# Row staging for the h store and the starting sums: five in-place row slots, starting sums stored from the GpSimd queue, gather and scatter order in the block loop

A Trainium2 kernel in raw Bass, reviewed for correctness before it was run.

## The reference

~~~python
import jax, jax.numpy as jnp
from jax import lax
import numpy as np
D_MODEL = 1024
BATCH = 1
SEQ = 512
DEPTH = 1
DEC_BATCH = 8
DEC_SEQ = 1
PAST_LEN = 4096
PAGE_SIZE = 128
D_POOL = D_MODEL // 2
D_RNN = D_MODEL - D_POOL
POOL_WINDOWS = (2, 4, 8, 16)
N_POOL_GROUPS = len(POOL_WINDOWS)
POOL_GROUP = D_POOL // N_POOL_GROUPS
POOL_BUF = max(POOL_WINDOWS) - 1
RNN_HEADS = 8
RNN_HEAD_DIM = D_RNN // RNN_HEADS
CONV_WIDTH = 4
LRU_C = 8.0
D_IN = D_POOL + 2 * D_RNN
N_MEM = 256
XA_HEADS = 4
XA_HEAD_DIM = D_MODEL // XA_HEADS
N_EXPERTS = 64
TOP_K = 8
N_EXPERT_GROUPS = 8
TOPK_GROUPS = 4
D_EXPERT = D_MODEL // 4
D_SHARED = D_EXPERT
ROUTED_SCALE = 2.5
MOE_BLOCK = 128
EPS = 1e-6
kernel_name = 'hybrid_pool_rglru_moe_step'
def rms_norm(x, g):
    xf = x.astype(jnp.float32)
    y = xf * lax.rsqrt(jnp.mean(xf * xf, axis=-1, keepdims=True) + EPS)
    return (y * g.astype(jnp.float32)).astype(x.dtype)
def multiscale_pool(u, prev, pos0, w_grp, scale):
    B, S, _ = u.shape
    ext = jnp.concatenate([prev.astype(u.dtype), u], axis=1)
    extf = ext.astype(jnp.float32)
    cs = jnp.concatenate([jnp.zeros((B, 1, D_POOL), jnp.float32), jnp.cumsum(extf, axis=1)], axis=1)
    pos = pos0 + jnp.arange(S)
    hi = cs[:, POOL_BUF + 1:]
    means = []
    for g, w in enumerate(POOL_WINDOWS):
        sl = slice(g * POOL_GROUP, (g + 1) * POOL_GROUP)
        lo = cs[:, POOL_BUF + 1 - w: POOL_BUF + 1 - w + S, sl]
        cnt = jnp.minimum(w, pos + 1).astype(jnp.float32)[None, :, None]
        means.append((hi[..., sl] - lo) / cnt)
    mean = jnp.stack(means, axis=2)
    d = mean - u.astype(jnp.float32).reshape(B, S, N_POOL_GROUPS, POOL_GROUP)
    y = jnp.einsum('bsgc,gcd->bsgd', d, w_grp.astype(jnp.float32)).reshape(B, S, D_POOL)
    y = y * scale.astype(jnp.float32)
    return y.astype(u.dtype), ext[:, -POOL_BUF:]
def causal_conv(u, prev, w, b):
    S = u.shape[1]
    ext = jnp.concatenate([prev.astype(u.dtype), u], axis=1)
    y = b + sum(ext[:, k:k + S] * w[k] for k in range(CONV_WIDTH))
    return y, ext[:, -(CONV_WIDTH - 1):]
def block_diag(x, w, b):
    B, S, _ = x.shape
    y = jnp.einsum('bshi,hij->bshj', x.reshape(B, S, RNN_HEADS, RNN_HEAD_DIM), w.astype(x.dtype))
    return y.reshape(B, S, D_RNN) + b.astype(x.dtype)
def rg_lru(x, h0, pos0, wa, ba, wx, bx, lam):
    B, S, _ = x.shape
    xf = x.astype(jnp.float32)
    r = jax.nn.sigmoid(block_diag(xf, wa, ba))
    i = jax.nn.sigmoid(block_diag(xf, wx, bx))
    log_a = -LRU_C * r * jax.nn.softplus(-lam.astype(jnp.float32))
    a = jnp.exp(log_a)
    mult = jnp.sqrt(-jnp.expm1(2.0 * log_a))
    pos = pos0 + jnp.arange(S)
    mult = jnp.where((pos == 0)[None, :, None], 1.0, mult)
    bt = mult * i * xf
    def step(h, ab):
        a_t, b_t = ab
        h = a_t * h + b_t
        return h, h
    hT, hs = lax.scan(step, h0.astype(jnp.float32), (a.swapaxes(0, 1), bt.swapaxes(0, 1)))
    return hs.swapaxes(0, 1).astype(x.dtype), hT.astype(h0.dtype)
def mixing(x, pool_prev, conv_prev, h0, pos0, g, w_in, pool_w, pool_scale, conv_w, conv_b,
           wa, ba, wx, bx, lam, g_pool, g_rnn, w_out):
    h = rms_norm(x, g)
    z = h @ w_in
    u_pool = z[..., :D_POOL]
    u_rnn = z[..., D_POOL:D_POOL + D_RNN]
    u_gate = z[..., D_POOL + D_RNN:]
    y_pool, pool_state = multiscale_pool(u_pool, pool_prev, pos0, pool_w, pool_scale)
    c, conv_state = causal_conv(u_rnn, conv_prev, conv_w, conv_b)
    hs, hT = rg_lru(c, h0, pos0, wa, ba, wx, bx, lam)
    y_rnn = hs * jax.nn.gelu(u_gate)
    merged = jnp.concatenate([rms_norm(y_pool, g_pool), rms_norm(y_rnn, g_rnn)], axis=-1)
    return merged @ w_out, pool_state, conv_state, hT
def memory_kv(mem, g, wk, wv):
    m = rms_norm(mem, g)
    B, M, _ = m.shape
    k = (m @ wk).reshape(B, M, XA_HEADS, XA_HEAD_DIM)
    v = (m @ wv).reshape(B, M, XA_HEADS, XA_HEAD_DIM)
    return k, v
def cross_attention(x, k, v, g, wq, wo):
    B, S, _ = x.shape
    h = rms_norm(x, g)
    q = (h @ wq).reshape(B, S, XA_HEADS, XA_HEAD_DIM)
    s = jnp.einsum('bshd,bmhd->bhsm', q.astype(jnp.float32), k.astype(jnp.float32)) * (XA_HEAD_DIM ** -0.5)
    p = jax.nn.softmax(s, axis=-1)
    o = jnp.einsum('bhsm,bmhd->bshd', p, v.astype(jnp.float32)).reshape(B, S, D_MODEL)
    return o.astype(x.dtype) @ wo
def route(h, w_r, bias):
    T = h.shape[0]
    scores = jax.nn.sigmoid(h.astype(jnp.float32) @ w_r.astype(jnp.float32))
    biased = scores + bias.astype(jnp.float32)
    grp = biased.reshape(T, N_EXPERT_GROUPS, N_EXPERTS // N_EXPERT_GROUPS)
    grp_score = lax.top_k(grp, 2)[0].sum(-1)
    _, gidx = lax.top_k(grp_score, TOPK_GROUPS)
    gmask = jnp.any(gidx[..., None] == jnp.arange(N_EXPERT_GROUPS), axis=-2)
    emask = jnp.repeat(gmask, N_EXPERTS // N_EXPERT_GROUPS, axis=1)
    masked = jnp.where(emask, biased, -jnp.inf)
    _, eidx = lax.top_k(masked, TOP_K)
    w = jnp.take_along_axis(scores, eidx, axis=-1)
    w = w / jnp.sum(w, axis=-1, keepdims=True) * ROUTED_SCALE
    return eidx, w
def routed_experts(h, eidx, gw, w_gate, w_up, w_down):
    T, D = h.shape
    A = T * TOP_K
    flat_e = eidx.reshape(-1)
    flat_tok = jnp.arange(A, dtype=jnp.int32) // TOP_K
    flat_w = gw.reshape(-1)
    order = jnp.argsort(flat_e)
    se, st, sw = flat_e[order], flat_tok[order], flat_w[order]
    counts = jnp.bincount(flat_e, length=N_EXPERTS)
    padded = (counts + MOE_BLOCK - 1) // MOE_BLOCK * MOE_BLOCK
    pad_end = jnp.cumsum(padded)
    pad_start = pad_end - padded
    start = jnp.cumsum(counts) - counts
    dest = pad_start[se] + jnp.arange(A) - start[se]
    n_blocks = -(-A // MOE_BLOCK) + N_EXPERTS
    cap = n_blocks * MOE_BLOCK
    tok_buf = jnp.full((cap,), T, jnp.int32).at[dest].set(st)
    w_buf = jnp.zeros((cap,), jnp.float32).at[dest].set(sw)
    blk_exp = jnp.minimum(jnp.searchsorted(pad_end, jnp.arange(n_blocks) * MOE_BLOCK, side='right'), N_EXPERTS - 1)
    h_pad = jnp.concatenate([h, jnp.zeros((1, D), h.dtype)], axis=0)
    def body(acc, blk):
        tok, wt, e = blk
        xb = h_pad[tok]
        a = jax.nn.silu(xb @ w_gate[e]) * (xb @ w_up[e])
        yb = (a @ w_down[e]).astype(jnp.float32) * wt[:, None]
        return acc.at[tok].add(yb), None
    acc, _ = lax.scan(body, jnp.zeros((T + 1, D), jnp.float32),
                      (tok_buf.reshape(n_blocks, MOE_BLOCK), w_buf.reshape(n_blocks, MOE_BLOCK), blk_exp))
    return acc[:T].astype(h.dtype)
def moe_ffn(x, g, w_r, bias, w_gate, w_up, w_down, s_gate, s_up, s_down):
    B, S, D = x.shape
    h = rms_norm(x, g).reshape(B * S, D)
    eidx, gw = route(h, w_r, bias)
    y = routed_experts(h, eidx, gw, w_gate, w_up, w_down)
    y = y + (jax.nn.silu(h @ s_gate) * (h @ s_up)) @ s_down
    return y.reshape(B, S, D)
def setup_inputs(seed: int = 0) -> dict:
    key = jax.random.key(seed)
    ks = iter(jax.random.split(key, 48))
    f32 = jnp.float32
    def nrm(shape, scale):
        return jax.random.normal(next(ks), shape, f32) * scale
    def gain(shape):
        return 1.0 + 0.05 * jax.random.normal(next(ks), shape, f32)
    L = DEPTH
    a0 = jax.random.uniform(next(ks), (L, D_RNN), f32, minval=0.9, maxval=0.999)
    return {
        'x_prompt': nrm((BATCH, SEQ, D_MODEL), 1.0),
        'x_sample': nrm((DEC_BATCH, DEC_SEQ, D_MODEL), 1.0),
        'state_pool': nrm((L, DEC_BATCH, POOL_BUF, D_POOL), 1.0),
        'state_conv': nrm((L, DEC_BATCH, CONV_WIDTH - 1, D_RNN), 1.0),
        'state_h': nrm((L, DEC_BATCH, D_RNN), 1.0),
        'cache_mem_k': nrm((L, DEC_BATCH, N_MEM, XA_HEADS, XA_HEAD_DIM), 1.0),
        'cache_mem_v': nrm((L, DEC_BATCH, N_MEM, XA_HEADS, XA_HEAD_DIM), 1.0),
        'mem_prompt': nrm((BATCH, N_MEM, D_MODEL), 1.0),
        'norm_mix': gain((L, D_MODEL)),
        'w_in': nrm((L, D_MODEL, D_IN), D_MODEL ** -0.5),
        'pool_w': nrm((L, N_POOL_GROUPS, POOL_GROUP, POOL_GROUP), POOL_GROUP ** -0.5),
        'pool_scale': gain((L, D_POOL)),
        'conv_w': nrm((L, CONV_WIDTH, D_RNN), 0.5),
        'conv_b': nrm((L, D_RNN), 0.02),
        'gate_a_w': nrm((L, RNN_HEADS, RNN_HEAD_DIM, RNN_HEAD_DIM), RNN_HEAD_DIM ** -0.5),
        'gate_a_b': nrm((L, D_RNN), 0.02),
        'gate_x_w': nrm((L, RNN_HEADS, RNN_HEAD_DIM, RNN_HEAD_DIM), RNN_HEAD_DIM ** -0.5),
        'gate_x_b': nrm((L, D_RNN), 0.02),
        'lru_lambda': jnp.log(a0) - jnp.log1p(-a0),
        'norm_pool_out': gain((L, D_POOL)),
        'norm_rnn_out': gain((L, D_RNN)),
        'w_out': nrm((L, D_MODEL, D_MODEL), D_MODEL ** -0.5),
        'norm_xattn': gain((L, D_MODEL)),
        'norm_mem': gain((L, D_MODEL)),
        'xa_wq': nrm((L, D_MODEL, D_MODEL), D_MODEL ** -0.5),
        'xa_wk': nrm((L, D_MODEL, D_MODEL), D_MODEL ** -0.5),
        'xa_wv': nrm((L, D_MODEL, D_MODEL), D_MODEL ** -0.5),
        'xa_wo': nrm((L, D_MODEL, D_MODEL), D_MODEL ** -0.5),
        'norm_ffn': gain((L, D_MODEL)),
        'router_w': nrm((L, D_MODEL, N_EXPERTS), D_MODEL ** -0.5),
        'router_bias': nrm((L, N_EXPERTS), 0.01),
        'exp_w_gate': nrm((L, N_EXPERTS, D_MODEL, D_EXPERT), D_MODEL ** -0.5),
        'exp_w_up': nrm((L, N_EXPERTS, D_MODEL, D_EXPERT), D_MODEL ** -0.5),
        'exp_w_down': nrm((L, N_EXPERTS, D_EXPERT, D_MODEL), D_EXPERT ** -0.5),
        'sh_w_gate': nrm((L, D_MODEL, D_SHARED), D_MODEL ** -0.5),
        'sh_w_up': nrm((L, D_MODEL, D_SHARED), D_MODEL ** -0.5),
        'sh_w_down': nrm((L, D_SHARED, D_MODEL), D_SHARED ** -0.5),
        'norm_final': gain((D_MODEL,)),
    }
def reference(x_prompt, x_sample, state_pool, state_conv, state_h, cache_mem_k, cache_mem_v, mem_prompt,
              norm_mix, w_in, pool_w, pool_scale, conv_w, conv_b, gate_a_w, gate_a_b, gate_x_w, gate_x_b,
              lru_lambda, norm_pool_out, norm_rnn_out, w_out, norm_xattn, norm_mem, xa_wq, xa_wk, xa_wv, xa_wo,
              norm_ffn, router_w, router_bias, exp_w_gate, exp_w_up, exp_w_down, sh_w_gate, sh_w_up, sh_w_down,
              norm_final):
    xp, xs = x_prompt, x_sample
    Bp = xp.shape[0]
    zero_pool = jnp.zeros((Bp, POOL_BUF, D_POOL), xp.dtype)
    zero_conv = jnp.zeros((Bp, CONV_WIDTH - 1, D_RNN), xp.dtype)
    zero_h = jnp.zeros((Bp, D_RNN), xp.dtype)
    pool_p, conv_p, h_p, mk_p, mv_p = [], [], [], [], []
    pool_s, conv_s, h_s = [], [], []
    for l in range(DEPTH):
        mix_w = (norm_mix[l], w_in[l], pool_w[l], pool_scale[l], conv_w[l], conv_b[l], gate_a_w[l], gate_a_b[l],
                 gate_x_w[l], gate_x_b[l], lru_lambda[l], norm_pool_out[l], norm_rnn_out[l], w_out[l])
        moe_w = (norm_ffn[l], router_w[l], router_bias[l], exp_w_gate[l], exp_w_up[l], exp_w_down[l],
                 sh_w_gate[l], sh_w_up[l], sh_w_down[l])
        d, ps, cs, hT = mixing(xp, zero_pool, zero_conv, zero_h, 0, *mix_w)
        xp = xp + d
        mk, mv = memory_kv(mem_prompt, norm_mem[l], xa_wk[l], xa_wv[l])
        xp = xp + cross_attention(xp, mk, mv, norm_xattn[l], xa_wq[l], xa_wo[l])
        xp = xp + moe_ffn(xp, *moe_w)
        pool_p.append(ps); conv_p.append(cs); h_p.append(hT); mk_p.append(mk); mv_p.append(mv)
        d, ps, cs, hT = mixing(xs, state_pool[l], state_conv[l], state_h[l], PAST_LEN, *mix_w)
        xs = xs + d
        xs = xs + cross_attention(xs, cache_mem_k[l], cache_mem_v[l], norm_xattn[l], xa_wq[l], xa_wo[l])
        xs = xs + moe_ffn(xs, *moe_w)
        pool_s.append(ps); conv_s.append(cs); h_s.append(hT)
    y_prompt = rms_norm(xp, norm_final)
    y_sample = rms_norm(xs, norm_final)
    return (y_prompt, y_sample,
            jnp.stack(pool_p), jnp.stack(conv_p), jnp.stack(h_p), jnp.stack(mk_p), jnp.stack(mv_p),
            jnp.stack(pool_s), jnp.stack(conv_s), jnp.stack(h_s))
_drawn_inputs = setup_inputs
def setup_inputs(seed=0):
    import zlib
    import numpy as np
    out = dict(_drawn_inputs(seed))
    spreads = {}
    factors = {}
    for name, (base, spread) in spreads.items():
        noise = np.random.default_rng([zlib.crc32(name.encode()), seed]).standard_normal(out[name].shape)
        drawn = base * np.exp(spread * noise) if base else spread * noise
        out[name] = __import__('jax').numpy.asarray(drawn.astype(out[name].dtype))
    for name, factor in factors.items():
        out[name] = (out[name] * factor).astype(out[name].dtype)
    return out
~~~

## The kernel before

This version passed the check below.

Parts that the change does not touch are left out, as marked.

~~~python
from contextlib import ExitStack
import concourse.bass as bass
from concourse import mybir
F32, I32, U32 = mybir.dt.float32, mybir.dt.int32, mybir.dt.uint32
ACT, ALU, AX = mybir.ActivationFunctionType, mybir.AluOpType, mybir.AxisListType
P = 128
D = 1024
KD = D // P
SEQ, DEC = 512, 8
NT = SEQ + DEC
HALF = NT // 2
TT = SEQ // P
TILES = [(t * P, P) for t in range(TT)] + [(SEQ, DEC)]
NTT = len(TILES)
DP = D // 2
KP = DP // P
WINDOWS = (2, 4, 8, 16)
PBUF, CBUF = 15, 3
NMEM, MT = 256, 2
HEADS, HD = 4, 256
NE, NG, EG, TOPG = 64, 8, 8, 4
FE, KF = 256, 2
EPS = 1e-6
SCALE = HD ** -0.5
LRU_C = 8.0
ROUTED = 2.5
FAR = 1024
RING = 3
MAXB = P
ROWS = [("norm_mix", 8), ("norm_xattn", 8), ("norm_mem", 8), ("norm_ffn", 8), ("pool_scale", 4), ("conv_w", 16),
        ("conv_b", 4), ("gate_a_b", 4), ("gate_x_b", 4), ("lru_lambda", 4), ("norm_pool_out", 4), ("norm_rnn_out", 4)]
COL, NROWS = {}, 0
# ... lines 33 to 42 left out
class Products:
    def __init__(self, order, made, taken):
        self.names = [n for n, _ in order]
        self.no = {n: j for j, n in enumerate(self.names)}
        self.by = [e for _, e in order]
        self.made, self.taken = made, taken
        self.at = [self.by[:j + 1].count(e) for j, e in enumerate(self.by)]
        self.began, self.sent = 0, dict.fromkeys(taken, 0)
    def begin(self, pe, name):
# ... lines 52 to 73 left out
def product_order():
# ... lines 75 to 95 left out
    o += [("rt", "act")]
    o += [(("hR", t), "act") for t in range(NTT)]
    for m in range(KF):
        o += [(("sg", m), "act"), (("su", m), "dve")]
    o += [("pos", "dve"), ("tab", "dve")]
    for t in range(NTT):
        o += [(("xR", t), "act"), (("sd", t), "dve")]
    return o
def trunk(nc, x_prompt, x_sample, state_pool, state_conv, state_h, cache_mem_k, cache_mem_v, mem_prompt, norm_mix,
# ... lines 105 to 107 left out
          y_prompt, y_sample, new_pool_p, new_conv_p, new_h_p, new_k, new_v, new_pool_s, new_conv_s, new_h_s,
          h_rows, acc_rows, q_rows):
    with ExitStack() as ctx:
        def sb(name, shape, dt=F32):
            return ctx.enter_context(nc.sbuf_tensor(name, shape, dt))
        def sem(name):
            return ctx.enter_context(nc.semaphore(name))
# ... lines 115 to 171 left out
        KT = view(regA, 0, KD, NMEM)
        mT = view(regA, 2048, KD, NMEM)
        Kt, Vt = view(regA, 4096, MT, D), view(regA, 6144, MT, D)
        qT = view(regL, 0, KD, NT)
        PT = view(regL, 4160, 2, MT, SEQ)
        kc = view(regL, 6208, 2, MT, D)
        vspare = [view(regL, 10304, MT, D), view(regL, 12352, MT, D)]
        qb = view(regA, 8192, 2, D)
        pr = view(regA, 10240, 4, NMEM)
        sS = view(regA, 11264, MT, DEC * HEADS)
        pSm = view(regA, 11328, NMEM)
        pST = view(regA, 11584, MT, DEC * HEADS)
        qsr = view(regB, 0, D)
        oT = hT
        vc = [view(regC, 2048 * j, MT, D) for j in range(4)] + vspare + [kc[:, 0], kc[:, 1]]
        sgw, suw = view(regC, 0, KD, FE), view(regC, 2048, KD, FE)
        sdw = view(regC, 4096, KF, D)
        rw = view(regC, 6144, KD, NE)
        sco = view(regC, 6656, NTT, NE)
        bia = view(regC, 6976, NTT, NE)
        rbias = view(regC, 7296, NE)
        msk = view(regC, 7360, NTT, NE)
        gwt = view(regC, 7680, NTT, NE)
        rows = view(regL, 0, 3, D)
        accw = view(regL, 3072, 2, D)
        sA = view(regL, 5120, KF, NT)
        m8 = view(regL, 6160, NTT, NG * 8)
        gs = view(regL, 6480, NTT, NG)
        g8 = view(regL, 6520, NTT, 8)
        gi = view(regL, 6560, NTT, 8)
        gif = view(regL, 6600, NTT, 8)
        gmk = view(regL, 6640, NTT, NG)
        geq = view(regL, 6680, NTT, NG)
        pen = view(regL, 6720, NTT, NG)
        top = view(regL, 6760, NTT, 8)
        mrep = view(regL, 6800, NTT, NE)
        wsu = view(regL, 7120, NTT)
        valid = view(regL, 7125, NTT)
        iot8 = view(regL, 7130, NG)
        low = view(regL, 7140, P)
        slot = view(regL, 7268, NTT, NE)
        nblk, bend, bbase = view(regL, 7588, NE), view(regL, 7652, NE), view(regL, 7716, NE)
        iotp = view(regL, 7780, 1)
        ebc = view(regL, 7781, 2)
        j3 = view(regL, 7784, 48)
        cmp = view(regL, 7832, NE)
        iots = view(regL, 7896, P)
        NI = view(regL, 8024, 8)
        ET = view(regL, 8032, P)
# ... lines 221 to 232 left out
        WG = [view(regA, 0, 2, KD * FE), view(regA, 6144, 2, KD * FE), view(regB, 0, 2, KD * FE)]
        WD = [view(regA, 4096, KF, D), view(regA, 10240, KF, D), view(regB, 4096, KF, D)]
# ... lines 235 to 237 left out
        pair = [ctx.enter_context(nc.psum_tensor(f"pair{j}", [P, 2, 512], F32)) for j in range(3)]
        pS = ctx.enter_context(nc.psum_tensor("pS", [P, 2, 512], F32))
        made, act_took, dve_took = sem("made"), sem("act_took"), sem("dve_took")
        J = Products(product_order(), made, {"act": act_took, "dve": dve_took})
        x_in, rows_in, states_in, mem_in = sem("x_in"), sem("rows_in"), sem("states_in"), sem("mem_in")
        win_in = [sem(f"win_in{j}") for j in range(3)]
        wk_in, wv_in, bd_in, plw_in = sem("wk_in"), sem("wv_in"), sem("bd_in"), sem("plw_in")
        wout_in, wq_in, wo_in, sh_in, rw_in = sem("wout_in"), sem("wq_in"), sem("wo_in"), sem("sh_in"), sem("rw_in")
        consts, bd_zero = sem("consts"), sem("bd_zero")
        dve_step, act_step, pool_step = sem("dve_step"), sem("act_step"), sem("pool_step")
        squares, ss_done, root, inverse, normed = sem("squares"), sem("ss_done"), sem("root"), sem("inverse"), sem("normed")
        mem_scaled, mem_ss, mem_inv = sem("mem_scaled"), sem("mem_ss"), sem("mem_inv")
        conv_done, lru_a, lru_s, lru_m2, lru_m, y_rnn, padded = (
            sem(s) for s in ("conv_done", "lru_a", "lru_s", "lru_m2", "lru_m", "y_rnn", "padded"))
        sp_ready, pooled, d_ready = sem("sp_ready"), sem("pooled"), sem("d_ready")
        stored = sem("stored")
        q_stored, qb_in, qb_used = sem("q_stored"), [sem("qb_in0"), sem("qb_in1")], sem("qb_used")
        kc_in, v_in = [sem("kc_in0"), sem("kc_in1")], [sem(f"v_in{j}") for j in range(3)]
        att_max, att_exp, att_norm = sem("att_max"), sem("att_exp"), sem("att_norm")
        s_max, s_exp, s_norm, s_score = sem("s_max"), sem("s_exp"), sem("s_norm"), sem("s_score")
        silu_done, gated, routed = sem("silu_done"), sem("gated"), sem("routed")
        h_stored, sums_begun = [sem(f"h_stored{j}") for j in range(3)], [sem(f"sums_begun{j}") for j in range(2)]
        acc_ready, sums_landed, rows_left, clear = sem("acc_ready"), sem("sums_landed"), sem("rows_left"), sem("clear")
        masked, row_table = sem("masked"), sem("row_table")
        wg_in, wd_in = [sem(f"wg_in{j}") for j in range(RING)], [sem(f"wd_in{j}") for j in range(RING)]
        onehot, counted, slots_made, idx_ready = sem("onehot"), sem("counted"), sem("slots_made"), sem("idx_ready")
        sp_in, sp_exp, tab_ready = sem("sp_in"), sem("sp_exp"), sem("tab_ready")
        gath_in = [sem(f"gath_in{j}") for j in range(RING)]
        turned, turned_a, turned_d, gu_made, silu_b, act_b = (sem(s) for s in ("turned", "turned_a", "turned_d", "gu_made", "silu_b", "act_b"))
        at_made, at_taken, down_made, down_a, down_d, sidx_ready = (
            sem(s) for s in ("at_made", "at_taken", "down_made", "down_a", "down_d", "sidx_ready"))
        sco_ones = sem("sco_ones")
        fin_in, fin_ss, fin_root, fin_inv, fin_y, fin_g = (sem(s) for s in ("fin_in", "fin_ss", "fin_root", "fin_inv", "fin_y", "fin_g"))
        block = ctx.enter_context(nc.Block())
        halves = lambda v: v.rearrange("p (h n) -> p h n", h=2)
        def turns(eng):
            return eng.value_load(NI[0:1, 0:1].bitcast(I32), min_val=1, max_val=40)
        @block.sync
        def _(sp):
            xp = x_prompt.rearrange("o (t p) d -> p (o t) d", p=P)
            for t in range(TT):
                sp.dma_start(xraw[:, t, :], xp[:, t, :]).then_inc(x_in, 16)
            sp.dma_start(xraw[0:DEC, TT, :], x_sample.rearrange("b o d -> b (o d)")).then_inc(x_in, 16)
# ... lines 281 to 291 left out
            win = w_in.rearrange("o (k p) n -> p (o k) n", p=P)
            for j, c in enumerate((1, 2, 0)):
                sp.dma_start(w_in_v[:, :, c * DP:(c + 1) * DP], win[:, :, c * DP:(c + 1) * DP]).then_inc(win_in[j], 16)
                if j == 0:
                    sp.wait_ge(bd_zero, 1)
                    for s, src in enumerate((gate_a_w, gate_x_w)):
                        for half in range(2):
                            lo = half * 64
# ... lines 300 to 335 left out
            sp.wait_ge(q_stored, 16)
            sp.wait_ge(stored, 16 * 10)
            for b in range(DEC):
                if b >= 2:
                    sp.wait_ge(qb_used, b - 1)
                    sp.dma_start(kc[:, b % 2], ck[:, b]).then_inc(kc_in[b % 2], 16)
                sp.dma_start(qb[:, b % 2, :], q_rows[b, :].partition_broadcast(P)).then_inc(qb_in[b % 2], 16)
                if b == 0:
                    sp.dma_start(view(regB, 0, KD, D), xa_wo.rearrange("o (k p) n -> p (o k) n", p=P)).then_inc(wo_in, 16)
            sp.wait_ge(qb_used, DEC)
            for b in (6, 7):
                sp.dma_start(vc[b], cv[:, b]).then_inc(v_in[2], 16)
            sp.wait_ge(made, J.no["oS"] + 1)
            sp.dma_start(rw, router_w.rearrange("o (k p) e -> p (o k) e", p=P)).then_inc(rw_in, 16)
            sp.dma_start(rbias, router_bias[0].partition_broadcast(P)).then_inc(rw_in, 16)
            sp.dma_start(sgw, sh_w_gate.rearrange("o (k p) f -> p (o k) f", p=P)).then_inc(sh_in, 16)
            sp.dma_start(suw, sh_w_up.rearrange("o (k p) f -> p (o k) f", p=P)).then_inc(sh_in, 16)
            sp.dma_start(sdw, sh_w_down.rearrange("o (k p) d -> p (o k) d", p=P)).then_inc(sh_in, 16)
            for t, (t0, n) in enumerate(TILES):
                J.wait_taken(sp, ("hR", t))
                sp.dma_start(h_rows[t0:t0 + n, :], rows[0:n, t % 3, :]).then_inc(h_stored[t % 3], 16)
            sp.wait_ge(row_table, 1)
            sp.wait_ge(made, J.no[("x2", KD - 1)] + 1)
            n_turns = turns(sp)
            eg = exp_w_gate.rearrange("o e (p k) f -> (o e) p (k f)", p=P)
            eu = exp_w_up.rearrange("o e (p k) f -> (o e) p (k f)", p=P)
            ed = exp_w_down.rearrange("o e (p k) d -> (o e) p k d", p=P)
            def load(r, e, b):
                sp.wait_ge(gu_made, b + 1)
                sp.dma_start(WG[r][:, 0:1, :], eg[bass.ds(e, 1)].rearrange("e p n -> p e n")).then_inc(wg_in[r], 16)
                sp.dma_start(WG[r][:, 1:2, :], eu[bass.ds(e, 1)].rearrange("e p n -> p e n")).then_inc(wg_in[r], 16)
                sp.wait_ge(down_made, b + 1)
                sp.dma_start(WD[r][:, :, :], ed[bass.ds(e, 1)].rearrange("e p k d -> p (e k) d")).then_inc(wd_in[r], 16)
            e0 = sp.value_load(ET[0:1, 0:1].bitcast(I32), min_val=0, max_val=NE - 1)
            load(0, e0, 0)
            with sp.Fori(0, n_turns) as i:
                for j in range(RING):
                    e = sp.value_load(ET[0:1, bass.ds(i * RING + (j + 1), 1)].bitcast(I32), min_val=0, max_val=NE - 1)
                    load((j + 1) % RING, e, i * RING + (j + 1))
            sp.wait_ge(sums_landed, n_turns * (RING * 16) + 16)
            sp.dma_start(gfin, norm_final.partition_broadcast(P)).then_inc(fin_g, 16)
            for t, (t0, n) in enumerate(TILES):
                sp.dma_start(yf[0:n, t, :], acc_rows[t0:t0 + n, :]).then_inc(fin_in, 16)
            for t, (t0, n) in enumerate(TILES):
                sp.wait_ge(fin_y, t + 1)
                dst = y_prompt[0, t0:t0 + n, :] if t < TT else y_sample.rearrange("b o d -> b (o d)")
                sp.dma_start(dst, yf[0:n, t, :]).then_inc(stored, 16)
            sp.wait_ge(stored, 16 * 15)
        @block.gpsimd
        def _(pool):
            c = Count()
            def step(ins):
                pool.wait_ge(*c.add(ins, pool_step))
            step(pool.memset(ident[:, :], 0.0))
            pool.affine_select(out=ident[:, :], in_=ident[:, :], compare_op=ALU.not_equal, fill=1.0, base=0,
                               pattern=[[-1, P]], channel_multiplier=1).then_inc(consts, 1)
            pool.memset(ones[:, :], 1.0).then_inc(consts, 1)
            step(pool.memset(small[:, :], 0.0))
            pool.memset(eps_c, EPS).then_inc(consts, 1)
            pool.iota(r15, pattern=[[1, 16]], base=1, channel_multiplier=0,
                      allow_small_or_imprecise_dtypes=True).then_inc(consts, 1)
            pool.memset(bdw, 0.0).then_inc(bd_zero, 1)
            for g, w in enumerate(WINDOWS):
                J.wait_taken(pool, ("z", g))
                if g == 0:
# ... lines 401 to 410 left out
                    else:
                        step(ins)
                    src, have, n = ptmp[n % 2], 2 * have, n + 1
            pool.wait_ge(ss_done, 5)
            step(pool.memset(valid, 1.0))
            step(pool.memset(low, 1.0))
            pool.affine_select(out=valid[:, TT:TT + 1], in_=valid[:, TT:TT + 1], compare_op=ALU.is_gt, fill=0.0,
                               base=DEC, pattern=[[0, 1]], channel_multiplier=-1).then_inc(consts, 1)
            pool.affine_select(out=low, in_=low, compare_op=ALU.is_gt, fill=0.0, base=0, pattern=[[1, P]],
                               channel_multiplier=-1).then_inc(consts, 1)
            for out, pattern, base, up in ((iot8, [[1, NG]], 0, 0), (iotp, [[0, 1]], 0, 1), (j3, [[RING, 48]], 0, 0),
                                           (iots, [[1, P]], 0, 0), (rhsw[:, :, 0], [[P, NTT]], -FAR, 1)):
                pool.iota(out, pattern=pattern, base=base, channel_multiplier=up,
                          allow_small_or_imprecise_dtypes=True).then_inc(consts, 1)
            for j in range(RING):
                pool.memset(gath[j], 0.0).then_inc(consts, 1)
            pool.wait_ge(row_table, 1)
            pool.wait_ge(consts, 14)
            n_turns = turns(pool)
            limit = pool.to_reg(NT - 1)
            for t in range(2, NTT):
                pool.wait_ge(h_stored[t % 3], 16 * (t // 3 + 1))
            pool.sem_inc(rows_left, RING)
            def gather(r, b):
                pool.wait_ge(turned, b + 1)
                pool.wait_ge(idx_ready, b + 1)
                pool.sem_inc(clear, 1)
                pool.indirect_dma_start(gath[r], None, h_rows,
                                        bass.IndirectOffsetOnAxis(ap=idx[:, r:r + 1].bitcast(U32), axis=0),
                                        bounds_check=limit, oob_is_err=False).then_inc(gath_in[r], 16)
            def scatter(r, b):
                pool.wait_ge(sidx_ready, b + 1)
                pool.wait_ge(down_a, b + 2)
                pool.wait_ge(down_d, b + 2)
                pool.sem_inc(clear, 1)
                pool.indirect_dma_start(acc_rows, bass.IndirectOffsetOnAxis(ap=sidx[:, r:r + 1].bitcast(U32), axis=0),
                                        yX[r], None, bounds_check=limit, oob_is_err=False,
                                        compute_op=ALU.add).then_inc(sums_landed, 16)
            def landed(b):
                pool.wait_ge(sums_landed, b * 16 + 16)
                pool.sem_inc(rows_left, 1)
            for b in range(3):
                gather(b, b)
            for t in range(NTT - 2, NTT):
                pool.wait_ge(sums_begun[t % 2], 16 * (t // 2 + 1))
            with pool.Fori(0, n_turns) as i:
                for j in range(RING):
                    b = i * RING + (j + 1)
                    scatter(j, b - 1)
                    gather(j, b + 2)
                    landed(b - 1)
            scatter(0, n_turns * RING)
            landed(n_turns * RING)
        @block.scalar
        def _(a):
            c = Count()
            def rooted(width):
                n = c.n.get(id(root), 0)
                a.wait_ge(ss_done, n + 1)
                if n:
                    a.wait_ge(inverse, n)
                c.add(a.activation(ssq, pS[:, 0, 0:5], ACT.Sqrt, bias=eps_c, scale=1.0 / width), root)
            def squared(out, x):
                c.add(a.activation(out, x, ACT.Square), squares)
            a.wait_ge(consts, 4)
            for k in range(KD):
                J.wait_taken(a, ("xT", k))
                squared(hT[:, k, :], xT[:, k, :])
            rooted(D)
            a.wait_ge(sp_in, 1)
            c.add(a.activation(spt[:, 12:16], spt[:, 4:8], ACT.Exp), sp_exp)
            a.wait_ge(padded, 1)
            for i in range(KP):
                p = J.wait_made(a, ("z", 4 + i))
                J.take(a.copy(halves(uR[:, i, CBUF:CBUF + NT]), pair[p][:, :, 0:HALF]), ("z", 4 + i))
            for i in range(KP):
                p = J.wait_made(a, ("z", 8 + i))
# ... lines 488 to 493 left out
            for g in range(KP):
                p = J.wait_made(a, ("z", g))
                J.take(a.copy(halves(uP[:, g, PBUF:PBUF + NT]), pair[p][:, :, 0:HALF]), ("z", g))
            p = J.wait_made(a, "st")
            a.copy(stO[0:CBUF + DEC, 0, :], pair[p][0:CBUF + DEC, 0, :])
            J.take(a.copy(stO[0:PBUF + DEC, 1, :], pair[p][0:PBUF + DEC, 1, :]), "st")
            a.wait_ge(conv_done, KP)
            a.wait_ge(sp_ready, 2)
# ... lines 502 to 525 left out
            for what, out in (("K", Kt), ("V", Vt)):
                for t in range(MT):
                    p = J.wait_made(a, (what, t))
                    J.take(a.copy(out[:, t, :].rearrange("p (h n) -> p h n", h=2), pair[p][:, :, :]), (what, t))
            for q in range(2):
                p = J.wait_made(a, ("KT", q))
                J.take(a.copy(KT[:, 4 * q:4 * q + 4, :].rearrange("p (h k) n -> p h (k n)", h=2), pair[p][:, :, :]), ("KT", q))
            for g in range(KP):
                p = J.wait_made(a, ("yp", g))
# ... lines 535 to 544 left out
            p = J.wait_made(a, "hl")
            J.take(a.copy(hlO[0:1 + DEC, :], pair[p][0:1 + DEC, 0, :]), "hl")
            for m in range(KD):
                J.wait_taken(a, ("x1", m))
                squared(sqT[:, m, :], xT[:, m, :])
            rooted(D)
            for m in range(KD):
                p = J.wait_made(a, ("q", m))
                J.take(a.copy(halves(qT[:, m, :]), pair[p][:, :, 0:HALF]), ("q", m))
            p = J.wait_made(a, "qs")
            J.take(a.copy(qsr[0:DEC, :].rearrange("p (h n) -> p h n", h=2), pair[p][0:DEC, :, :]), "qs")
            a.wait_ge(stored, 16 * 10)
            steps = [(h, t) for h in range(HEADS) for t in range(TT)]
            def turn_p(h, t):
                p = J.wait_made(a, ("pT", h, t))
                J.take(a.copy(PT[:, h % 2, :, t * P:(t + 1) * P],
                              pair[p][:, 0, 0:NMEM].rearrange("p (m n) -> p m n", m=MT)), ("pT", h, t))
                if t == TT - 1:
                    for cc in range(2):
                        p = J.wait_made(a, ("o", h, cc))
                        J.take(a.copy(oT[:, 2 * h + cc, 0:SEQ], pair[p][:, 0, :]), ("o", h, cc))
            for n in range(len(steps) + 2):
                if n < len(steps):
# ... lines 568 to 575 left out
                    turn_p(*steps[n - 2])
            nb = DEC * HEADS
            p = J.wait_made(a, "sS")
            a.wait_ge(s_max, 1)
            J.take(a.activation(pSm[0:nb, :], pair[p][0:nb, 0, 0:NMEM], ACT.Exp, bias=snm[0:nb, :], scale=SCALE,
                                accum_out=sss[0:nb, :]), "sS")
            p = J.wait_made(a, "pS")
            J.take(a.copy(pST, pair[p][:, 0, 0:MT * nb].rearrange("p (m n) -> p m n", m=MT)), "pS")
            p = J.wait_made(a, "oS")
            J.take(a.copy(oT[:, :, SEQ:NT], pair[p][:, 0, 0:KD * DEC].rearrange("p (k b) -> p k b", k=KD)), "oS")
            for m in range(KD):
                J.wait_taken(a, ("x2", m))
                squared(sqT[:, m, :], xT[:, m, :])
            rooted(D)
            p = J.wait_made(a, "rt")
            a.wait_ge(sco_ones, 1)
            a.activation(sco[:, 0:TT, :], pair[p][:, 0, 0:TT * NE].rearrange("p (t e) -> p t e", t=TT), ACT.Sigmoid)
            J.take(a.activation(sco[0:DEC, TT, :], pair[p][0:DEC, 0, TT * NE:NTT * NE], ACT.Sigmoid), "rt")
            for t, (t0, n) in enumerate(TILES):
                p = J.wait_made(a, ("hR", t))
                if t >= 3:
                    a.wait_ge(h_stored[t % 3], 16 * (t // 3))
                J.take(a.copy(rows[0:n, t % 3, :].rearrange("p (h n) -> p h n", h=2), pair[p][0:n, :, :]), ("hR", t))
            for m in range(KF):
                p = J.wait_made(a, ("sg", m))
                J.take(a.activation(halves(sA[:, m, :]), pair[p][:, :, 0:HALF], ACT.Silu), ("sg", m))
            for t in range(2, NTT):
                a.wait_ge(h_stored[t % 3], 16 * (t // 3 + 1))
            for t, (t0, n) in enumerate(TILES):
                p = J.wait_made(a, ("xR", t))
                if t >= 3:
                    a.wait_ge(acc_ready, t - 2)
                J.take(a.copy(rows[0:n, t % 3, :].rearrange("p (h n) -> p h n", h=2), pair[p][0:n, :, :]), ("xR", t))
                a.wait_ge(acc_ready, t + 1)
                a.dma_start(acc_rows[t0:t0 + n, :], accw[0:n, t % 2, :]).then_inc(sums_begun[t % 2], 16)
            a.wait_ge(row_table, 1)
            n_turns = turns(a)
            a.sem_inc(down_a, 1)
            def silu(b, first=False):
                a.wait_ge(gu_made, b + (1 + RING))
                if not first:
                    a.wait_ge(act_b, b)
                a.activation(sil, pair[0][:, 0, 0:FE], ACT.Silu).then_inc(silu_b, 1)
            def turn(b):
                a.wait_ge(turned, b + (1 + RING))
                a.copy(hX[:, 0:4, :].rearrange("p k n -> p (k n)"), pair[1][:, 0, :]).then_inc(turned_a, 1)
            def at(b):
                a.wait_ge(at_made, b + 1)
                a.copy(aX.rearrange("p k n -> p (k n)"), pair[0][:, 1, 0:FE]).then_inc(at_taken, 1)
            def down(r, b):
                a.wait_ge(down_made, b + (1 + RING))
                a.wait_ge(sidx_ready, b + 1)
                a.activation(yX[r][:, 0:512], pair[2][:, 0, :], ACT.Copy, scale=swl[:, r:r + 1]).then_inc(down_a, 1)
            turn(0)
            silu(0, first=True)
            turn(1)
            with a.Fori(0, n_turns) as i:
                for j in range(RING):
                    b = i * RING + (j + 1)
# ... lines 635 to 637 left out
                    down(j, b - 1)
            at(n_turns * RING)
            down(0, n_turns * RING)
            a.wait_ge(fin_in, 16 * NTT)
            for t, (t0, n) in enumerate(TILES):
                if t:
                    a.wait_ge(fin_ss, t)
# ... lines 645 to 648 left out
        def _(v):
# ... lines 650 to 703 left out
            for i in range(KP):
# ... lines 705 to 708 left out
                for k in range(1, 4):
# ... lines 710 to 715 left out
                    else:
                        c.add(ins, conv_done)
            for g, w in enumerate(WINDOWS):
                v.wait_ge(pooled, g + 1)
                step(v.tensor_reduce(dT[:, g, SEQ:NT], stP[:, g, :, PBUF - w + 1:PBUF], AX.X, ALU.add))
# ... lines 721 to 733 left out
            step(v.memset(rT[:, :, 0:1], 1.0))
            t0 = [mark(v.tensor_tensor(iT[:, i, :], iT[:, i, :], rT[:, i, :], ALU.mult)) for i in range(KP)]
            t1 = []
            for i in range(KP):
                v.wait_ge(*t0[i])
                t1.append(mark(v.tensor_tensor(iT[:, i, :], iT[:, i, :], cT[:, i, :], ALU.mult)))
            v.wait_ge(*t1[-1])
# ... lines 741 to 840 left out
            step(v.tensor_scalar(wsu, wsu, ROUTED, None, ALU.mult))
            t0 = mark(v.tensor_tensor(gwt, gwt, wsu.unsqueeze(2).to_broadcast((P, NTT, NE)), ALU.mult))
            c.add(v.tensor_tensor(msk, msk, valid.unsqueeze(2).to_broadcast((P, NTT, NE)), ALU.mult), masked)
            for m in range(KF):
# ... lines 845 to 847 left out
            p = J.wait_made(v, "pos")
            v.wait_ge(*t0)
            cnt = pair[p][:, 0, NTT * NE:(NTT + 1) * NE]
            step(v.tensor_scalar(nblk, cnt, 0.0, None, ALU.is_gt))
# ... lines 852 to 854 left out
            step(v.tensor_tensor(bbase, bend, nblk, ALU.subtract))
            step(v.tensor_scalar(bbase, bbase, float(P), 1.0, ALU.mult, ALU.add))
            J.take(v.tensor_tensor(slot, pair[p][:, 0, 0:NTT * NE].rearrange("p (t e) -> p t e", t=NTT), over(bbase, NE), ALU.add), "pos")
            J.wait_taken(v, "pos")
            step(v.tensor_tensor(slot, slot, msk, ALU.mult))
            step(v.tensor_scalar(slot, slot, -1.0, None, ALU.add))
            step(v.tensor_scalar(cmp, bend, iotp, 0.0, ALU.is_le, ALU.add, accum_out=ebc[:, 0:1]))
            c.add(v.tensor_scalar(ebc[:, 0:1], ebc[:, 0:1], float(NE - 1), None, ALU.min), tab_ready)
            step(v.tensor_scalar(ebc[:, 1:2], bend[:, NE - 1:NE], -1.0, None, ALU.add))
            step(v.tensor_scalar(cmp[:, 0:48], j3, ebc[:, 1:2], 0.0, ALU.is_lt, ALU.add, accum_out=cmp[:, 48:49]))
            step(v.tensor_copy(NI[:, 0:1].bitcast(I32), cmp[:, 48:49]))
            p = J.wait_made(v, "tab")
            J.take(v.tensor_copy(ET[0:1, :].bitcast(I32), pair[p][0:1, 0, 0:P]), "tab")
            J.wait_taken(v, "tab")
            c.add(v.tensor_copy(cmp[:, 49:50], cmp[:, 48:49]), row_table)
            v.wait_ge(row_table, 1)
            n_turns = turns(v)
            for t, (t0_, n) in enumerate(TILES):
                p = J.wait_made(v, ("sd", t))
                J.wait_taken(v, ("xR", t))
                if t >= 2:
                    v.wait_ge(sums_begun[t % 2], 16 * (t // 2))
                J.take(v.tensor_tensor(accw[0:n, t % 2, :].rearrange("p (h n) -> p h n", h=2),
                                       rows[0:n, t % 3, :].rearrange("p (h n) -> p h n", h=2), pair[p][0:n, :, :], ALU.add), ("sd", t))
                J.wait_taken(v, ("sd", t))
                c.add(v.tensor_copy(cmp[:, 50:51], cmp[:, 48:49]), acc_ready)
            v.sem_inc(down_d, 1)
            def onehot_(b):
                e = v.value_load(ET[0:1, bass.ds(b, 1)].bitcast(I32), min_val=0, max_val=NE - 1)
                v.tensor_tensor(oneh, iots.unsqueeze(1).to_broadcast((P, NTT, P)),
                                slot[:, :, bass.ds(e, 1)].to_broadcast((P, NTT, P)), ALU.is_equal)
                v.tensor_copy(rhsw[:, :, 1:2], gwt[:, :, bass.ds(e, 1)]).then_inc(onehot, 1)
                v.wait_ge(onehot, b + 1)
                v.tensor_scalar(iots, iots, float(P), None, ALU.add).then_inc(counted, 1)
                v.wait_ge(counted, b + 1)
            def slots(r, b):
                v.wait_ge(slots_made, b + 1)
                v.tensor_copy(wsl[:, r:r + 1], pS[:, 0, 1:2])
                v.tensor_scalar(idx[:, r:r + 1].bitcast(U32), pS[:, 0, 0:1], float(FAR), None, ALU.add).then_inc(idx_ready, 1)
            def keep(r, b):
                v.wait_ge(idx_ready, b + 1)
                v.wait_ge(rows_left, b + 1)
                v.tensor_copy(swl[:, r:r + 1], wsl[:, r:r + 1])
                v.tensor_copy(sidx[:, r:r + 1].bitcast(U32), idx[:, r:r + 1].bitcast(U32)).then_inc(sidx_ready, 1)
# ... lines 899 to 916 left out
            turn(1)
            with v.Fori(0, n_turns) as i:
                for j in range(RING):
                    b = i * RING + (j + 1)
# ... lines 921 to 926 left out
                    down(j, b - 1)
            keep(0, n_turns * RING)
            down(0, n_turns * RING)
            v.wait_ge(fin_root, 1)
            v.reciprocal(fin[:, 10:15], fin[:, 5:10]).then_inc(fin_inv, 1)
            v.wait_ge(fin_inv, 1)
            v.wait_ge(fin_g, 16)
            for t, (t0_, n) in enumerate(TILES):
                v.scalar_tensor_tensor(yf[0:n, t, :], yf[0:n, t, :], fin[0:n, 10 + t:11 + t], gfin[0:n, :],
                                       ALU.mult, ALU.mult).then_inc(fin_y, 1)
        @block.tensor
        def _(pe):
# ... lines 939 to 948 left out
            def sum_squares(k, sq, first, last):
# ... lines 950 to 955 left out
                pe.wait_ge(squares, seen["squares"])
                for t, (t0, n) in enumerate(TILES):
                    ins = pe.matmul(pS[0:n, 0, t:t + 1], sq[:, k, t0:t0 + n], ones[:, 0:1], start=False,
                                    stop=last and t == NTT - 1, skip_group_check=True)
                if last:
                    ins.then_inc(ss_done, 1)
            def spread(name):
                p = J.begin(pe, name)
                pe.wait_ge(inverse, seen["norms"])
                for lo, hi, t in ((0, 128, 0), (128, 256, 1), (256, 260, 2), (260, 384, 2), (384, 512, 3), (512, 520, 4)):
                    h, t0 = lo // HALF, t * P
                    ins = pe.matmul(pair[p][:, h, lo - h * HALF:hi - h * HALF], rs[:, t:t + 1].to_broadcast((P, P)),
                                    ident[:, lo - t0:hi - t0], start=True, stop=True)
                J.made_by(ins)
            def normed_tiles(base, nb, tiles):
# ... lines 971 to 989 left out
            for k in range(KD):
                p = J.begin(pe, ("xT", k))
                for t, (t0, n) in enumerate(TILES):
                    out = pair[p][:, t // TT, t0 % SEQ:t0 % SEQ + n]
                    ins = pe.transpose(out, xraw[0:n, t, k * P:(k + 1) * P], ident[0:n, 0:n])
                J.made_by(ins)
# ... lines 996 to 998 left out
            ready = normed_tiles(0, "nb1", KD)
            for j, m0 in enumerate((4, 8)):
                pe.wait_ge(win_in[j], 16)
                for m in range(m0, m0 + 4):
                    project(("z", m), lambda k: w_in_v[:, k, m * P:(m + 1) * P], lambda k: hT[:, k, :], range(KD), ready)
            pe.wait_ge(bd_in, 16 * 4)
            for i in range(KP):
                pe.wait_ge(conv_done, i + 1)
                for s, what in enumerate("ri"):
                    project((what, i), lambda k: bdw[:, s, i, :], lambda k: cT[:, i, :], range(1))
            pe.wait_ge(win_in[2], 16)
# ... lines 1010 to 1134 left out
            pe.wait_ge(rw_in, 32)
            for t, (t0, n) in enumerate(TILES):
                for k in range(KD):
                    ready(k)
                    ins = pe.matmul(pair[p][0:n, 0, t * NE:(t + 1) * NE], hT[:, k, t0:t0 + n], rw[:, k, :], start=k == 0, stop=k == KD - 1)
            J.made_by(ins)
            def rows_of(name, src, t0, n):
                p = J.begin(pe, name)
                for k in range(KD):
                    ins = pe.transpose(pair[p][0:n, k // 4, (k % 4) * P:(k % 4 + 1) * P], src[:, k, t0:t0 + n], ident[:, :])
                J.made_by(ins)
            for t, (t0, n) in enumerate(TILES):
                rows_of(("hR", t), hT, t0, n)
            pe.wait_ge(sh_in, 48)
            for m in range(KF):
# ... lines 1150 to 1161 left out
            J.made_by(pe.transpose(pair[p][0:1, 0, 0:P], ebc[:, 0:1], ident[:, :]))
            for t, (t0, n) in enumerate(TILES):
                rows_of(("xR", t), xT, t0, n)
                p = J.begin(pe, ("sd", t))
                for m in range(KF):
                    J.wait_taken(pe, ("su", m))
                    for h in range(2):
                        ins = pe.matmul(pair[p][0:n, h, :], sA[:, m, t0:t0 + n], sdw[:, m, h * 512:(h + 1) * 512],
                                        start=m == 0, stop=m == KF - 1)
                J.made_by(ins)
            pe.sem_inc(gu_made, RING)
            pe.sem_inc(down_made, RING)
            pe.sem_inc(turned, RING)
            pe.wait_ge(row_table, 1)
            n_turns = turns(pe)
            J.wait_taken(pe, ("xR", NTT - 1))
            J.wait_taken(pe, ("sd", NTT - 1))
            J.wait_taken(pe, "pos")
            def slots(b):
# ... lines 1181 to 1228 left out
            turn(1, 1, 0)
            with pe.Fori(0, n_turns) as i:
                for j in range(RING):
                    b = i * RING + (j + 1)
# ... lines 1233 to 1238 left out
                    down(j, b - 1, i)
            turn_act(n_turns * RING)
            down(0, n_turns * RING, n_turns)
_INS = ["x_prompt", "x_sample", "state_pool", "state_conv", "state_h", "cache_mem_k", "cache_mem_v", "mem_prompt",
        "norm_mix", "w_in", "pool_w", "pool_scale", "conv_w", "conv_b", "gate_a_w", "gate_a_b", "gate_x_w",
# ... lines 1244 to 1246 left out
_OUTS = [(1, SEQ, D), (DEC, 1, D), (1, 1, PBUF, DP), (1, 1, CBUF, DP), (1, 1, DP), (1, 1, NMEM, HEADS, HD),
         (1, 1, NMEM, HEADS, HD), (1, DEC, PBUF, DP), (1, DEC, CBUF, DP), (1, DEC, DP)]
def kernel(**inputs):
# ... lines 1250 to 1254 left out
    for name in _INS:
        a = _np.ascontiguousarray(inputs[name])
        arrays[f"in_{name}"] = a
        args.append(nc.dram_tensor(f"in_{name}", a.shape, F32, kind="ExternalInput").ap())
    for i, shape in enumerate(_OUTS):
        args.append(nc.dram_tensor(f"out_{i}", shape, F32, kind="ExternalOutput").ap())
    for name, shape in (("h_rows", (NT, D)), ("acc_rows", (NT, D)), ("q_rows", (DEC, D))):
        args.append(nc.dram_tensor(name, shape, F32, kind="Internal").ap())
# ... lines 1263 to 1266 left out
~~~

## The change

The three-slot `rows` ring and two-slot `accw` ring become one `rows` view with a slot for each of the five token tiles. The ring-reuse waits then disappear, and the shared-expert sum is added into the row in place. GpSimd now stores the starting sums itself and counts them on `sums_landed`, the semaphore the scatter-adds already use. In the block loop the next gather is issued before the current scatter. Each scatter waits for its predecessor just before it is issued, so the GpSimd queue no longer sits idle after each scatter.

~~~diff
--- before.py
+++ after.py
@@ -191,10 +191,9 @@
         bia = view(regC, 6976, NTT, NE)
         rbias = view(regC, 7296, NE)
         msk = view(regC, 7360, NTT, NE)
         gwt = view(regC, 7680, NTT, NE)
-        rows = view(regL, 0, 3, D)
-        accw = view(regL, 3072, 2, D)
+        rows = view(regL, 0, NTT, D)
         sA = view(regL, 5120, KF, NT)
         m8 = view(regL, 6160, NTT, NG * 8)
         gs = view(regL, 6480, NTT, NG)
         g8 = view(regL, 6520, NTT, 8)
@@ -255,10 +254,9 @@
         kc_in, v_in = [sem("kc_in0"), sem("kc_in1")], [sem(f"v_in{j}") for j in range(3)]
         att_max, att_exp, att_norm = sem("att_max"), sem("att_exp"), sem("att_norm")
         s_max, s_exp, s_norm, s_score = sem("s_max"), sem("s_exp"), sem("s_norm"), sem("s_score")
         silu_done, gated, routed = sem("silu_done"), sem("gated"), sem("routed")
-        h_stored, sums_begun = [sem(f"h_stored{j}") for j in range(3)], [sem(f"sums_begun{j}") for j in range(2)]
-        acc_ready, sums_landed, rows_left, clear = sem("acc_ready"), sem("sums_landed"), sem("rows_left"), sem("clear")
+        h_stored, acc_ready, sums_landed, rows_left, clear = sem("h_stored"), sem("acc_ready"), sem("sums_landed"), sem("rows_left"), sem("clear")
         masked, row_table = sem("masked"), sem("row_table")
         wg_in, wd_in = [sem(f"wg_in{j}") for j in range(RING)], [sem(f"wd_in{j}") for j in range(RING)]
         onehot, counted, slots_made, idx_ready = sem("onehot"), sem("counted"), sem("slots_made"), sem("idx_ready")
         sp_in, sp_exp, tab_ready = sem("sp_in"), sem("sp_exp"), sem("tab_ready")
@@ -352,9 +350,9 @@
             sp.dma_start(suw, sh_w_up.rearrange("o (k p) f -> p (o k) f", p=P)).then_inc(sh_in, 16)
             sp.dma_start(sdw, sh_w_down.rearrange("o (k p) d -> p (o k) d", p=P)).then_inc(sh_in, 16)
             for t, (t0, n) in enumerate(TILES):
                 J.wait_taken(sp, ("hR", t))
-                sp.dma_start(h_rows[t0:t0 + n, :], rows[0:n, t % 3, :]).then_inc(h_stored[t % 3], 16)
+                sp.dma_start(h_rows[t0:t0 + n, :], rows[0:n, t, :]).then_inc(h_stored, 16)
             sp.wait_ge(row_table, 1)
             sp.wait_ge(made, J.no[("x2", KD - 1)] + 1)
             n_turns = turns(sp)
             eg = exp_w_gate.rearrange("o e (p k) f -> (o e) p (k f)", p=P)
@@ -371,9 +369,9 @@
             with sp.Fori(0, n_turns) as i:
                 for j in range(RING):
                     e = sp.value_load(ET[0:1, bass.ds(i * RING + (j + 1), 1)].bitcast(I32), min_val=0, max_val=NE - 1)
                     load((j + 1) % RING, e, i * RING + (j + 1))
-            sp.wait_ge(sums_landed, n_turns * (RING * 16) + 16)
+            sp.wait_ge(sums_landed, n_turns * (RING * 16) + 16 * (NTT + 1))
             sp.dma_start(gfin, norm_final.partition_broadcast(P)).then_inc(fin_g, 16)
             for t, (t0, n) in enumerate(TILES):
                 sp.dma_start(yf[0:n, t, :], acc_rows[t0:t0 + n, :]).then_inc(fin_in, 16)
             for t, (t0, n) in enumerate(TILES):
@@ -427,11 +425,9 @@
             pool.wait_ge(row_table, 1)
             pool.wait_ge(consts, 14)
             n_turns = turns(pool)
             limit = pool.to_reg(NT - 1)
-            for t in range(2, NTT):
-                pool.wait_ge(h_stored[t % 3], 16 * (t // 3 + 1))
-            pool.sem_inc(rows_left, RING)
+            pool.wait_ge(h_stored, 16 * NTT)
             def gather(r, b):
                 pool.wait_ge(turned, b + 1)
                 pool.wait_ge(idx_ready, b + 1)
                 pool.sem_inc(clear, 1)
@@ -441,27 +437,28 @@
             def scatter(r, b):
                 pool.wait_ge(sidx_ready, b + 1)
                 pool.wait_ge(down_a, b + 2)
                 pool.wait_ge(down_d, b + 2)
+                pool.wait_ge(sums_landed, b * 16 + 16 * NTT)
+                pool.sem_inc(rows_left, 1)
                 pool.sem_inc(clear, 1)
                 pool.indirect_dma_start(acc_rows, bass.IndirectOffsetOnAxis(ap=sidx[:, r:r + 1].bitcast(U32), axis=0),
                                         yX[r], None, bounds_check=limit, oob_is_err=False,
                                         compute_op=ALU.add).then_inc(sums_landed, 16)
-            def landed(b):
-                pool.wait_ge(sums_landed, b * 16 + 16)
-                pool.sem_inc(rows_left, 1)
             for b in range(3):
                 gather(b, b)
-            for t in range(NTT - 2, NTT):
-                pool.wait_ge(sums_begun[t % 2], 16 * (t // 2 + 1))
+            for t, (t0, n) in enumerate(TILES):
+                pool.wait_ge(acc_ready, t + 1)
+                pool.dma_start(acc_rows[t0:t0 + n, :], rows[0:n, t, :]).then_inc(sums_landed, 16)
+            pool.wait_ge(sums_landed, 16 * NTT)
+            pool.sem_inc(rows_left, RING - 1)
             with pool.Fori(0, n_turns) as i:
                 for j in range(RING):
                     b = i * RING + (j + 1)
+                    gather(j, b + 2)
                     scatter(j, b - 1)
-                    gather(j, b + 2)
-                    landed(b - 1)
             scatter(0, n_turns * RING)
-            landed(n_turns * RING)
+            pool.wait_ge(sums_landed, n_turns * (RING * 16) + 16 * (NTT + 1))
         @block.scalar
         def _(a):
             c = Count()
             def rooted(width):
@@ -592,23 +589,16 @@
             a.activation(sco[:, 0:TT, :], pair[p][:, 0, 0:TT * NE].rearrange("p (t e) -> p t e", t=TT), ACT.Sigmoid)
             J.take(a.activation(sco[0:DEC, TT, :], pair[p][0:DEC, 0, TT * NE:NTT * NE], ACT.Sigmoid), "rt")
             for t, (t0, n) in enumerate(TILES):
                 p = J.wait_made(a, ("hR", t))
-                if t >= 3:
-                    a.wait_ge(h_stored[t % 3], 16 * (t // 3))
-                J.take(a.copy(rows[0:n, t % 3, :].rearrange("p (h n) -> p h n", h=2), pair[p][0:n, :, :]), ("hR", t))
+                J.take(a.copy(rows[0:n, t, :].rearrange("p (h n) -> p h n", h=2), pair[p][0:n, :, :]), ("hR", t))
             for m in range(KF):
                 p = J.wait_made(a, ("sg", m))
                 J.take(a.activation(halves(sA[:, m, :]), pair[p][:, :, 0:HALF], ACT.Silu), ("sg", m))
-            for t in range(2, NTT):
-                a.wait_ge(h_stored[t % 3], 16 * (t // 3 + 1))
+            a.wait_ge(h_stored, 16 * NTT)
             for t, (t0, n) in enumerate(TILES):
                 p = J.wait_made(a, ("xR", t))
-                if t >= 3:
-                    a.wait_ge(acc_ready, t - 2)
-                J.take(a.copy(rows[0:n, t % 3, :].rearrange("p (h n) -> p h n", h=2), pair[p][0:n, :, :]), ("xR", t))
-                a.wait_ge(acc_ready, t + 1)
-                a.dma_start(acc_rows[t0:t0 + n, :], accw[0:n, t % 2, :]).then_inc(sums_begun[t % 2], 16)
+                J.take(a.copy(rows[0:n, t, :].rearrange("p (h n) -> p h n", h=2), pair[p][0:n, :, :]), ("xR", t))
             a.wait_ge(row_table, 1)
             n_turns = turns(a)
             a.sem_inc(down_a, 1)
             def silu(b, first=False):
@@ -871,12 +861,10 @@
             n_turns = turns(v)
             for t, (t0_, n) in enumerate(TILES):
                 p = J.wait_made(v, ("sd", t))
                 J.wait_taken(v, ("xR", t))
-                if t >= 2:
-                    v.wait_ge(sums_begun[t % 2], 16 * (t // 2))
-                J.take(v.tensor_tensor(accw[0:n, t % 2, :].rearrange("p (h n) -> p h n", h=2),
-                                       rows[0:n, t % 3, :].rearrange("p (h n) -> p h n", h=2), pair[p][0:n, :, :], ALU.add), ("sd", t))
+                row = rows[0:n, t, :].rearrange("p (h n) -> p h n", h=2)
+                J.take(v.tensor_tensor(row, row, pair[p][0:n, :, :], ALU.add), ("sd", t))
                 J.wait_taken(v, ("sd", t))
                 c.add(v.tensor_copy(cmp[:, 50:51], cmp[:, 48:49]), acc_ready)
             v.sem_inc(down_d, 1)
             def onehot_(b):
~~~

## The check

The check is the build for the chip, then a run in the instruction-level simulator with its race detector on. The run must end, and the outputs must be finite and agree with the reference within bounds. The ways it can end:

A. it passes
B. a data race: two accesses to the same memory (SBUF, PSUM or DRAM) that nothing orders, a PSUM bank conflict among them
C. a semaphore race: a wait that different increments can meet, or an increment or clear that is not ordered with a wait and can change what the wait sees
D. deadlock or hang: instructions wait on each other for ever, whether the build finds the cycle, the simulator stops, or the run times out
E. NaN or inf turns up in an output or on the way
F. wrong values: finite, but they differ from the reference by more than the check allows
G. a read of memory that was never written or still holds another tile's data, or an access out of bounds
H. the build refuses the kernel: no space, an operand or instruction that the hardware rules do not allow, or a check of the builder such as low-precision accumulation
I. the chip stops the program with an error

## The review, before the run

**Space.** `rows = view(regL, 0, NTT, D)` covers columns 0 to 5120, the same span as the old 3072 + 2048. `sA` still starts at 5120. Slots 3 and 4 are now written at `hR`, earlier than `accw` was, over the old `qT` (to 4160) and `PT` (from 4160). PE reads both for attention, and ACT writes a slot only after `J.wait_made(a, ("hR", t))`, which follows those matmuls in PE order. Safe.

**h_stored.** Five SP stores add 16 each. Both remaining waiters, GpSimd and ACT, ask for the full `16 * NTT` = 80, so a mixed partial count cannot satisfy either. ACT overwrites the slots with `xR` only after that wait. Safe.

**In-place add.** DVE waits `J.wait_taken(v, ("xR", t))` and adds one PSUM operand with identical SBUF input and output patterns. It then waits for its own take before the copy that raises `acc_ready`. GpSimd waits `acc_ready, t + 1` before storing the slot. Safe.

**sums_landed.** The five stores give 80. `scatter(r, b)` waits `b * 16 + 16 * NTT`, which is exactly everything issued before it. Scatter 0 therefore follows all starting sums, and each scatter follows its predecessor, so the read-modify-writes of `acc_rows` cannot overlap. The total is 80 + 16(3n + 1) = 48n + 96. SP and GpSimd both finally wait for `n_turns * (RING * 16) + 16 * (NTT + 1)` = 48n + 96. Safe.

**rows_left.** It starts at `RING - 1` = 2, and scatter b adds 1 after scatters 0 to b-1 have landed, giving b + 3. `keep(r, b + 2)` waits for b + 3 and overwrites the slot of scatter b-1, which has landed. This protects `sidx`, `swl` and, through `sidx_ready`, `yX`.

**Deadlock.** In trip b GpSimd now waits for `idx_ready` ≥ b + 3 before scatter b-1. If DVE runs `keep(b-1)` ahead of `slots(b+2)`, that keep needs `rows_left` ≥ b. Scatters 0 to b-2 have already made it 2 + (b-1) = b + 1. The first trip needs 1 and has 2. The closing `keep(0, 3n)` needs 3n + 1 and has 3n + 2. Before the loop, gathers 0 to 2 depend on DVE slots, and DVE's sums loop no longer waits for any store. No cycle found.

**Gather moved earlier.** `turned` ≥ b + 3, with PE's initial 3, means turns 0 to b-1 are done, so `gath[r]` has been read. `idx_ready` covers the indices. Neither guard depended on the scatter coming first. `clear` is incremented as often as before, and no visible line waits on it.

**Least trusted place.** The old `rows` were finished once DVE had read them. Now a store reads all five slots, and it is issued only after gathers 0 to 2. Anything in `regL` 0 to 3072 that is written while the block pipeline fills would race with that store. Candidates are `oneh`, `hX`, `sil` and `aX`, whose views are in omitted lines.

`yX` is covered even if it lies there. `keep(0)` needs `rows_left`, which rises only after `pool.wait_ge(sums_landed, 16 * NTT)`. That wait is redundant for scatter 0, so its placement suggests this overlap was considered.

By size, `regL` reaches at least 14400 (`vspare`) and the visible views end at 8160. `gath`, `hX`, `oneh` and three 256-wide buffers need about 5.5K of the 6240 left, so they can sit above 8160. `gath` cannot sit in the row slots, because its early memset would collide with them.

**ACT without its acc_ready waits.** `turn(0)` and `silu(0)` need gather 0, which needs `idx_ready`. DVE raises that after its sums loop, so the order against DVE's reads still holds transitively.

**Numerics and build.** The arithmetic is unchanged. A plain fp32 SBUF-to-DRAM store from GpSimd is legal, and there are fewer semaphores.

Chances: A 80%, B 8%, C 2%, D 4%, E 1%, F 2%, G 1%, H 1%, I 1%.

Forecast: A

## The result

The version passed the check.

## Why

The check passed, so nothing it tests went wrong on its input: the build, the race detector, termination and the values. The lines below account for the places most at risk.

**Starting sums.** DVE adds in place with `J.take(v.tensor_tensor(row, row, pair[p][0:n, :, :], ALU.add), ("sd", t))`. It waits for that take, and only then issues the copy that raises `acc_ready`. GpSimd waits `pool.wait_ge(acc_ready, t + 1)` before it stores the slot.

**First use of the slots.** Each slot holds an `h` row until SP has stored it and is then overwritten by `xR`. ACT's `a.wait_ge(h_stored, 16 * NTT)` asks for 80, which is the sum of all five stores. A smaller count could be met by parts of several stores, and ACT could then overwrite a slot still being read.

**Accumulation into `acc_rows`.** Five stores bring `sums_landed` to 80. Scatter b waits for `b * 16 + 16 * NTT`, which is exactly what was issued before it. The starting sums therefore land before scatter 0, and only one scatter is in flight at a time. Had the old base of 16 stayed, the 80 from the starting stores would by itself have met the waits of scatters 0 to 4, and two accumulating scatters could have been in flight at once. The starting stores would still have landed first, because GpSimd waits `pool.wait_ge(sums_landed, 16 * NTT)` before the loop.

**The end of the block loop.** There are 3n + 1 scatters, where n is `n_turns`, so the total is 48n + 96. SP's `sp.wait_ge(sums_landed, n_turns * (RING * 16) + 16 * (NTT + 1))` asks for 48n + 96. With the old constant SP would have asked for 48n + 16, and could have read `acc_rows` while late scatters were open.

**Reuse of `sidx`, `swl` and `yX`.** The increment of `rows_left` moved from after a scatter has landed to just before the next one is issued. The initial value fell from `RING` to `RING - 1` to match. `keep` for block 3 waits for 4, and it reuses the slot of scatter 0. Two increments are needed, and the second comes after scatter 1's wait for 96, so scatter 0 has landed. With the initial value left at 3, the increment before scatter 0 would have sufficed, and the wait in `keep` would no longer have shown that scatter 0 had landed before DVE replaced `sidx`.

**Order of gather and scatter.** In code order GpSimd runs gather b+1, scatter b-2, gather b+2, scatter b-1. Gather b+2 waits for DVE's `idx_ready`. A `keep` for block b needs `rows_left` at b + 1, which scatter b-2 supplies before gather b+2. DVE would hang this if it required the `keep` for block b+1 before the slots of block b+2. The closing `keep(0, n_turns * RING)` points to `keep` running one block behind, and the passing run shows no hang.

**What stays open.** The views of `gath`, `hX`, `oneh`, `aX`, `sil` and `yX` are in lines left out, as is most of the DVE and PE loop bodies. Whether any of these buffers lies over the `rows` slots cannot be read here. On this point the pass says that the detector found no unordered access and that the values agreed. No run above gives a speed, and the slips named above are not run.

## On a chip

A simulator pass does not show the timing or concurrency of real DMA queues, and no chip run is shown. The ordering relied on here matches the Trainium skill's page "DMA: Bandwidth & Descriptors": a full completion count means the data has landed, and an accumulating DMA must wait for earlier writers of the same bytes. The same page says GpSimd DMAs have their descriptors made in software, so how much the moved stores delay the queue is open.

## The review in hindsight

The forecast was right. Two counts decided it. The first was `sums_landed`, with 80 from the stores, `b * 16 + 16 * NTT` before each scatter and 48n + 96 at the end. The second was `rows_left`, where the review counted from the lower start of 2 and found that `keep` still waits until the scatter whose slot it overwrites has landed. Checking the hang with numbers, including the closing `keep`, was the right answer to moving the gather forward.

One step is weak. On the overlap between `rows` and the block buffers the review argues that the placement of `pool.wait_ge(sums_landed, 16 * NTT)` "suggests this overlap was considered". That reads intent into a line and proves nothing about addresses. The size estimate beside it, which leaves out `yX`, shows that the other buffers could fit elsewhere, not that they do. The views that would settle it are left out, so keeping some weight on B was fair.

## What to carry to other kernels

When an increment moves from after an operation has finished to before the next one starts, recount the initial value together with every wait on that semaphore; here `RING` became `RING - 1`. When further DMAs join an existing semaphore, recount every threshold on it and add their full total to each wait that comes after them, the final wait on other engines included. For accumulating DMAs, check that each wait equals the sum of everything issued before it on that semaphore, and that earlier writers counted on other semaphores are waited for too, because the Trainium skill's DMA page says a partial count does not tell which bytes have landed.
